# Expert FFN: the early low-part weight split of each following job moves from VectorE to GpSimd, with adjusted waits on the shared split counter

A Trainium2 kernel in raw Bass, reviewed for correctness before it was run.

## The reference

~~~python
import jax
import jax.numpy as jnp
from jax import lax
import numpy as np
D_MODEL = 1024
BATCH = 1
SEQ = 256
DEPTH = 2
D_GROUP = D_MODEL // 4
HEAD_DIM = 64
N_GROUP_HEADS = D_GROUP // HEAD_DIM
RWKV_LORA_DECAY = 64
RWKV_LORA_AAA = 64
RWKV_LORA_GATE = 128
RWKV_LN_EPS = 64e-5
DILATED_PATTERNS = ((128, 1), (512, 4), (2048, 16))
MLA_Q_RANK = D_MODEL // 4
MLA_KV_RANK = D_MODEL // 8
MLA_NOPE_DIM = 64
MLA_ROPE_DIM = 32
MLA_V_DIM = D_GROUP // N_GROUP_HEADS
HGRN_CHUNK = 16
D_FF = 2816
N_EXPERTS = 8
TOP_K = 2
D_FF_EXPERT = 3584
ROPE_THETA = 10000.0
RMS_EPS = 1e-6
ATTN_BLOCK = 128
NEG_INF = -1e30
RWKV_COLS = (D_GROUP, D_GROUP, D_GROUP, RWKV_LORA_DECAY, RWKV_LORA_AAA, RWKV_LORA_GATE)
N_RWKV_COLS = sum(RWKV_COLS)
N_DIL_COLS = 3 * D_GROUP
MLA_COLS = (MLA_Q_RANK, MLA_KV_RANK, MLA_ROPE_DIM)
N_MLA_COLS = sum(MLA_COLS)
N_HGRN_COLS = 4 * D_GROUP
MIXER_COLS = (N_RWKV_COLS, N_DIL_COLS, N_MLA_COLS, N_HGRN_COLS)
N_IN_COLS = sum(MIXER_COLS)
N_DENSE_LAYERS = (DEPTH + 1) // 2
N_MOE_LAYERS = DEPTH // 2
kernel_name = 'hybrid_rwkv7_dilated_mla_hgrn2_moe'
def split_cols(a, sizes):
    out, start = [], 0
    for s in sizes:
        out.append(a[..., start:start + s])
        start += s
    return out
def rms_norm(x, w):
    xf = x.astype(jnp.float32)
    y = xf * lax.rsqrt(jnp.mean(xf * xf, axis=-1, keepdims=True) + RMS_EPS)
    return (y * w).astype(x.dtype)
def rope_tables(positions, dim):
    inv_freq = 1.0 / (ROPE_THETA ** (jnp.arange(0, dim, 2, dtype=jnp.float32) / dim))
    ang = positions.astype(jnp.float32)[..., None] * inv_freq
    return jnp.cos(ang), jnp.sin(ang)
def apply_rope(x, cos, sin):
    half = x.shape[-1] // 2
    x1 = x[..., :half].astype(jnp.float32)
    x2 = x[..., half:].astype(jnp.float32)
    c, s = cos[:, None], sin[:, None]
    return jnp.concatenate([x1 * c - x2 * s, x2 * c + x1 * s], axis=-1).astype(x.dtype)
def to_heads(t, n_heads):
    b, s, _ = t.shape
    return t.reshape(b, s, n_heads, -1).transpose(0, 2, 1, 3)
def token_shift(a, mu):
    prev = jnp.pad(a, ((0, 0), (1, 0), (0, 0)))[:, :-1]
    return a + (prev - a) * mu
def rwkv7_time_mix(cols, mu, w0, w2, a0, a2, g2, k_k, k_a, r_k, ln_w, ln_b):
    b_, t_, _ = cols.shape
    h_, n_ = N_GROUP_HEADS, HEAD_DIM
    r, k, v, xw, xa, xg = split_cols(token_shift(cols, mu), RWKV_COLS)
    w = -jax.nn.softplus(-(w0 + jnp.tanh(xw) @ w2).astype(jnp.float32)) - 0.5
    decay = jnp.exp(-jnp.exp(w))
    a = jax.nn.sigmoid((a0 + xa @ a2).astype(jnp.float32))
    g = (jax.nn.sigmoid(xg) @ g2).astype(jnp.float32)
    heads = lambda t: t.reshape(b_, t_, h_, n_)
    kk = heads((k * k_k).astype(jnp.float32))
    kk = kk / jnp.maximum(jnp.sqrt(jnp.sum(kk * kk, axis=-1, keepdims=True)), 1e-12)
    k = k.astype(jnp.float32) * (1.0 + (a - 1.0) * k_a)
    r_h, k_h, v_h = heads(r.astype(jnp.float32)), heads(k), heads(v.astype(jnp.float32))
    w_h, a_h = heads(decay), heads(a)
    def step(state, inp):
        r_t, w_t, k_t, v_t, kk_t, a_t = inp
        s_kk = jnp.einsum('bhvk,bhk->bhv', state, kk_t)
        state = (state * w_t[:, :, None, :]
                 - s_kk[..., None] * (kk_t * a_t)[:, :, None, :]
                 + v_t[..., None] * k_t[:, :, None, :])
        return state, jnp.einsum('bhvk,bhk->bhv', state, r_t)
    xs = tuple(jnp.moveaxis(t, 1, 0) for t in (r_h, w_h, k_h, v_h, kk, a_h))
    s0 = jnp.zeros((b_, h_, n_, n_), jnp.float32)
    _, y = lax.scan(step, s0, xs)
    y = jnp.moveaxis(y, 0, 1)
    mean = jnp.mean(y, axis=-1, keepdims=True)
    var = jnp.mean((y - mean) ** 2, axis=-1, keepdims=True)
    y = ((y - mean) * lax.rsqrt(var + RWKV_LN_EPS)).reshape(b_, t_, D_GROUP) * ln_w + ln_b
    bonus = jnp.sum(r_h * k_h * r_k.reshape(h_, n_), axis=-1, keepdims=True) * v_h
    y = y + bonus.reshape(b_, t_, D_GROUP)
    return (y * g).astype(cols.dtype)
def banded_causal_attention(q, k, v, span):
    *lead, l_, hd = q.shape
    blk = span
    nb = -(-l_ // blk)
    pad = nb * blk - l_
    padw = [(0, 0)] * len(lead) + [(0, pad), (0, 0)]
    q, k, v = (jnp.pad(t, padw).reshape(*lead, nb, blk, hd) for t in (q, k, v))
    def with_prev(t):
        prev = jnp.concatenate([jnp.zeros_like(t[..., :1, :, :]), t[..., :-1, :, :]], axis=-3)
        return jnp.concatenate([prev, t], axis=-2)
    kb, vb = with_prev(k), with_prev(v).astype(jnp.float32)
    s = jnp.einsum('...qd,...kd->...qk', q, kb).astype(jnp.float32) * (hd ** -0.5)
    dist = (jnp.arange(blk)[:, None] + blk) - jnp.arange(2 * blk)[None, :]
    in_band = (dist >= 0) & (dist <= span)
    after_start = (jnp.arange(nb)[:, None, None] > 0) | (jnp.arange(2 * blk)[None, None, :] >= blk)
    s = jnp.where(in_band & after_start, s, NEG_INF)
    m = jnp.max(s, axis=-1, keepdims=True)
    p = jnp.exp(s - m)
    den = jnp.sum(p, axis=-1, keepdims=True)
    o = jnp.einsum('...qk,...kd->...qd', p, vb) / den
    lse = (m + jnp.log(den))[..., 0]
    o = o.reshape(*lead, nb * blk, hd)[..., :l_, :]
    lse = lse.reshape(*lead, nb * blk)[..., :l_]
    return o, lse
def dilated_attention(q, k, v):
    b_, h_, t_, hd = q.shape
    outs, lses = [], []
    for window, dil in DILATED_PATTERNS:
        l_ = t_ // dil
        def fold(a):
            return a.reshape(b_, h_, l_, dil, hd).swapaxes(2, 3)
        o, lse = banded_causal_attention(fold(q), fold(k), fold(v), window // dil)
        outs.append(o.swapaxes(2, 3).reshape(b_, h_, t_, hd))
        lses.append(lse.swapaxes(2, 3).reshape(b_, h_, t_))
    weights = jax.nn.softmax(jnp.stack(lses), axis=0)
    return jnp.sum(weights[..., None] * jnp.stack(outs), axis=0)
def blocked_causal_attention(q, k, v):
    b_, h_, t_, dq = q.shape
    nb = t_ // ATTN_BLOCK
    qb = jnp.moveaxis(q.reshape(b_, h_, nb, ATTN_BLOCK, dq), 2, 0)
    vf = v.astype(jnp.float32)
    kpos = jnp.arange(t_)
    scale = dq ** -0.5
    def attend(args):
        q_blk, blk_idx = args
        s = jnp.einsum('bhqd,bhkd->bhqk', q_blk, k).astype(jnp.float32) * scale
        qpos = blk_idx * ATTN_BLOCK + jnp.arange(ATTN_BLOCK)
        s = jnp.where(kpos[None, :] <= qpos[:, None], s, NEG_INF)
        return jnp.einsum('bhqk,bhkd->bhqd', jax.nn.softmax(s, axis=-1), vf)
    o = lax.map(attend, (qb, jnp.arange(nb)))
    return jnp.moveaxis(o, 0, 2).reshape(b_, h_, t_, v.shape[-1])
def mla_attention(cols, q_norm, w_uq, kv_norm, w_ukv, cos_r, sin_r):
    b_, t_, _ = cols.shape
    h_ = N_GROUP_HEADS
    c_q, c_kv, k_rope = split_cols(cols, MLA_COLS)
    q = to_heads(rms_norm(c_q, q_norm) @ w_uq, h_)
    kv = to_heads(rms_norm(c_kv, kv_norm) @ w_ukv, h_)
    q_nope, q_rope = q[..., :MLA_NOPE_DIM], q[..., MLA_NOPE_DIM:]
    k_nope, v = kv[..., :MLA_NOPE_DIM], kv[..., MLA_NOPE_DIM:]
    q_rope = apply_rope(q_rope, cos_r, sin_r)
    k_rope = apply_rope(k_rope[:, None], cos_r, sin_r)
    qf = jnp.concatenate([q_nope, q_rope], axis=-1)
    kf = jnp.concatenate([k_nope, jnp.broadcast_to(k_rope, (b_, h_, t_, MLA_ROPE_DIM))], axis=-1)
    o = blocked_causal_attention(qf, kf, v)
    return o.transpose(0, 2, 1, 3).reshape(b_, t_, h_ * MLA_V_DIM).astype(cols.dtype)
def gated_linear_recurrence_chunked(q, k, v, log_f):
    b_, h_, t_, dk = q.shape
    dv = v.shape[-1]
    c_ = HGRN_CHUNK
    n_ = t_ // c_
    q, k, v, log_f = (t.reshape(b_, h_, n_, c_, t.shape[-1]) for t in (q, k, v, log_f))
    b = jnp.cumsum(log_f, axis=3)
    b_end = b[:, :, :, c_ - 1:]
    causal = jnp.tril(jnp.ones((c_, c_), dtype=bool))[:, :, None]
    diff = b[:, :, :, :, None, :] - b[:, :, :, None, :, :]
    intra_decay = jnp.exp(jnp.where(causal, diff, NEG_INF))
    scores = jnp.einsum('bhnck,bhnsk,bhncsk->bhncs', q, k, intra_decay)
    o_intra = jnp.einsum('bhncs,bhnsv->bhncv', scores, v)
    chunk_update = jnp.einsum('bhnsk,bhnsv->bhnkv', k * jnp.exp(b_end - b), v)
    chunk_decay = jnp.exp(b_end[:, :, :, 0])
    def step(state, inp):
        upd, dec = inp
        return state * dec[..., None] + upd, state
    s0 = jnp.zeros((b_, h_, dk, dv), q.dtype)
    _, s_start = lax.scan(step, s0, (jnp.moveaxis(chunk_update, 2, 0), jnp.moveaxis(chunk_decay, 2, 0)))
    o_inter = jnp.einsum('bhnck,nbhkv->bhncv', q * jnp.exp(b), s_start)
    return (o_intra + o_inter).reshape(b_, h_, t_, dv)
def hgrn2_mixer(cols, lower_bound, g_norm):
    b_, t_, _ = cols.shape
    h_, n_ = N_GROUP_HEADS, HEAD_DIM
    q, f, i, g = split_cols(cols, (D_GROUP,) * 4)
    heads = lambda t: to_heads(t, h_).astype(jnp.float32)
    z = heads(f)
    lb = lower_bound.astype(jnp.float32).reshape(h_, n_)[:, None, :]
    forget = lb + (1.0 - lb) * jax.nn.sigmoid(z)
    log_f = jnp.log(forget)
    k = 1.0 - forget
    o = gated_linear_recurrence_chunked(heads(jax.nn.silu(q)), k, heads(i), log_f)
    o = o * lax.rsqrt(jnp.mean(o * o, axis=-1, keepdims=True) + RMS_EPS)
    o = o.transpose(0, 2, 1, 3).reshape(b_, t_, D_GROUP) * g_norm
    return (o * jax.nn.silu(g)).astype(cols.dtype)
def swiglu(h, w1, w3, w2):
    return (jax.nn.silu(h @ w1) * (h @ w3)) @ w2
def moe_swiglu(h, w_router, w1, w3, w2):
    logits = (h @ w_router).astype(jnp.float32)
    top_v, top_i = lax.top_k(logits, TOP_K)
    gates = jax.nn.softmax(top_v, axis=-1)
    combine = jnp.sum(jax.nn.one_hot(top_i, N_EXPERTS, dtype=jnp.float32) * gates[..., None], axis=-2)
    out = jnp.zeros_like(h)
    for e in range(N_EXPERTS):
        out = out + combine[..., e:e + 1].astype(h.dtype) * swiglu(h, w1[e], w3[e], w2[e])
    return out
def setup_inputs(seed: int = 0) -> dict:
    key = jax.random.key(seed)
    keys = jax.random.split(key, 40)
    counter = [0]
    def nxt():
        kk = keys[counter[0]]
        counter[0] += 1
        return kk
    def nrm(shape, scale):
        return scale * jax.random.normal(nxt(), shape, jnp.float32)
    def gain(shape):
        return 1.0 + 0.02 * jax.random.normal(nxt(), shape, jnp.float32)
    x = nrm((BATCH, SEQ, D_MODEL), 1.0)
    positions = (jax.random.randint(nxt(), (BATCH, 1), 0, SEQ, dtype=jnp.int32)
                 + jnp.arange(SEQ, dtype=jnp.int32)[None, :])
    return {
        'x': x,
        'positions': positions,
        'mix_norm': gain((DEPTH, D_MODEL)),
        'w_in': nrm((DEPTH, D_MODEL, N_IN_COLS), D_MODEL ** -0.5),
        'w_out': nrm((DEPTH, D_MODEL, D_MODEL), D_MODEL ** -0.5),
        'rwkv_mu': jax.random.uniform(nxt(), (DEPTH, N_RWKV_COLS), jnp.float32),
        'rwkv_w0': nrm((DEPTH, D_GROUP), 0.5) - 1.0,
        'rwkv_w2': nrm((DEPTH, RWKV_LORA_DECAY, D_GROUP), 0.5 * RWKV_LORA_DECAY ** -0.5),
        'rwkv_a0': nrm((DEPTH, D_GROUP), 0.1),
        'rwkv_a2': nrm((DEPTH, RWKV_LORA_AAA, D_GROUP), RWKV_LORA_AAA ** -0.5),
        'rwkv_g2': nrm((DEPTH, RWKV_LORA_GATE, D_GROUP), RWKV_LORA_GATE ** -0.5),
        'rwkv_k_k': nrm((DEPTH, D_GROUP), 0.05) + 0.85,
        'rwkv_k_a': gain((DEPTH, D_GROUP)),
        'rwkv_r_k': nrm((DEPTH, D_GROUP), 0.1),
        'rwkv_ln_w': gain((DEPTH, D_GROUP)),
        'rwkv_ln_b': nrm((DEPTH, D_GROUP), 0.02),
        'mla_q_norm': gain((DEPTH, MLA_Q_RANK)),
        'mla_w_uq': nrm((DEPTH, MLA_Q_RANK, N_GROUP_HEADS * (MLA_NOPE_DIM + MLA_ROPE_DIM)), MLA_Q_RANK ** -0.5),
        'mla_kv_norm': gain((DEPTH, MLA_KV_RANK)),
        'mla_w_ukv': nrm((DEPTH, MLA_KV_RANK, N_GROUP_HEADS * (MLA_NOPE_DIM + MLA_V_DIM)), MLA_KV_RANK ** -0.5),
        'hgrn_lb_logits': nrm((DEPTH, D_GROUP), 1.0),
        'hgrn_g_norm': gain((DEPTH, D_GROUP)),
        'ffn_norm': gain((DEPTH, D_MODEL)),
        'ffn_w1': nrm((N_DENSE_LAYERS, D_MODEL, D_FF), D_MODEL ** -0.5),
        'ffn_w3': nrm((N_DENSE_LAYERS, D_MODEL, D_FF), D_MODEL ** -0.5),
        'ffn_w2': nrm((N_DENSE_LAYERS, D_FF, D_MODEL), D_FF ** -0.5),
        'moe_router': nrm((N_MOE_LAYERS, D_MODEL, N_EXPERTS), D_MODEL ** -0.5),
        'moe_w1': nrm((N_MOE_LAYERS, N_EXPERTS, D_MODEL, D_FF_EXPERT), D_MODEL ** -0.5),
        'moe_w3': nrm((N_MOE_LAYERS, N_EXPERTS, D_MODEL, D_FF_EXPERT), D_MODEL ** -0.5),
        'moe_w2': nrm((N_MOE_LAYERS, N_EXPERTS, D_FF_EXPERT, D_MODEL), D_FF_EXPERT ** -0.5),
        'final_norm': gain((D_MODEL,)),
    }
def reference(x, positions, mix_norm, w_in, w_out, rwkv_mu, rwkv_w0, rwkv_w2, rwkv_a0, rwkv_a2,
              rwkv_g2, rwkv_k_k, rwkv_k_a, rwkv_r_k, rwkv_ln_w, rwkv_ln_b, mla_q_norm, mla_w_uq,
              mla_kv_norm, mla_w_ukv, hgrn_lb_logits, hgrn_g_norm, ffn_norm, ffn_w1, ffn_w3, ffn_w2,
              moe_router, moe_w1, moe_w3, moe_w2, final_norm):
    b_, t_, _ = x.shape
    cos_d, sin_d = rope_tables(positions, HEAD_DIM)
    cos_m, sin_m = rope_tables(positions, MLA_ROPE_DIM)
    lb_sm = jax.nn.softmax(hgrn_lb_logits.astype(jnp.float32), axis=0)
    lower_bounds = jnp.cumsum(lb_sm, axis=0) - lb_sm[0]
    for layer in range(DEPTH):
        h = rms_norm(x, mix_norm[layer])
        c_rwkv, c_dil, c_mla, c_hgrn = split_cols(h @ w_in[layer], MIXER_COLS)
        y_a = rwkv7_time_mix(c_rwkv, rwkv_mu[layer], rwkv_w0[layer], rwkv_w2[layer], rwkv_a0[layer],
                             rwkv_a2[layer], rwkv_g2[layer], rwkv_k_k[layer], rwkv_k_a[layer],
                             rwkv_r_k[layer], rwkv_ln_w[layer], rwkv_ln_b[layer])
        q_d, k_d, v_d = (to_heads(t, N_GROUP_HEADS) for t in split_cols(c_dil, (D_GROUP,) * 3))
        y_b = dilated_attention(apply_rope(q_d, cos_d, sin_d), apply_rope(k_d, cos_d, sin_d), v_d)
        y_b = y_b.transpose(0, 2, 1, 3).reshape(b_, t_, D_GROUP).astype(x.dtype)
        y_c = mla_attention(c_mla, mla_q_norm[layer], mla_w_uq[layer], mla_kv_norm[layer],
                            mla_w_ukv[layer], cos_m, sin_m)
        y_d = hgrn2_mixer(c_hgrn, lower_bounds[layer], hgrn_g_norm[layer])
        x = x + jnp.concatenate([y_a, y_b, y_c, y_d], axis=-1) @ w_out[layer]
        h = rms_norm(x, ffn_norm[layer])
        if layer % 2 == 0:
            j = layer // 2
            x = x + swiglu(h, ffn_w1[j], ffn_w3[j], ffn_w2[j])
        else:
            j = layer // 2
            x = x + moe_swiglu(h, moe_router[j], moe_w1[j], moe_w3[j], moe_w2[j])
    return rms_norm(x, final_norm)
_drawn_inputs = setup_inputs
def setup_inputs(seed=0):
    import zlib
    import numpy as np
    out = dict(_drawn_inputs(seed))
    spreads = {}
    factors = {'rwkv_k_k': 42.177,
     'rwkv_ln_b': 10.634,
     'mla_q_norm': 3.992,
     'mla_kv_norm': 4.609,
     'hgrn_g_norm': 11.633,
     'final_norm': 21.464,
     'rwkv_a0': 2.845,
     'rwkv_k_a': 5.832,
     'rwkv_ln_w': 8.0,
     'ffn_norm': 3.291}
    for name, (base, spread) in spreads.items():
        noise = np.random.default_rng([zlib.crc32(name.encode()), seed]).standard_normal(out[name].shape)
        drawn = base * np.exp(spread * noise) if base else spread * noise
        out[name] = jnp.asarray(drawn.astype(out[name].dtype))
    for name, factor in factors.items():
        out[name] = (out[name] * factor).astype(out[name].dtype)
    return out
~~~

## The kernel before

This version passed the check below.

Parts that the change does not touch are left out, as marked.

~~~python
from contextlib import ExitStack
import numpy as np
import concourse.bass as bass
from concourse import mybir
F32 = mybir.dt.float32
F32R = mybir.dt.float32r
I32 = mybir.dt.int32
U32 = mybir.dt.uint32
BF16 = mybir.dt.bfloat16
ALU = mybir.AluOpType
ACT = mybir.ActivationFunctionType
AX = mybir.AxisListType
P = 128
D = 1024
T = 256
DEPTH = 2
KT = D // P
TT = T // P
G = D // 4
GT = G // P
HD = 64
NH = G // HD
NM = NH * TT
UQ = 96
FF = 2816
FE = 3584
NE = 8
C = P
MAXJOBS = 16
RWKV_EPS = 64e-5
RMS_EPS = 1e-6
DECAY = float(np.exp(np.float32(-0.5)))
NEG = -1e30
ROUND = 1.5 * 2.0 ** 23
TURN = (6.28125, 0.0019340515136718750, 1.2556659146e-06)
LEVELS = 7
UNITS = [(0, 256, False), (256, 256, False), (512, 256, False), (768, 256, False),
# ... lines 38 to 40 left out
NU = len(UNITS)
J_R, J_K, J_V, J_X, J_HQ, J_HF, J_HI, J_HG, J_DQ, J_DK, J_DV, J_CQ, J_CKV, J_KR = \
    0, 2, 4, 6, 8, 10, 12, 14, 16, 18, 20, 22, 24, 25
NO = 4
LU = NU + NO
RING_M = 4
SLOTS = 7
ORDER = (4, 5, 6, 1, 2, 3, 0)
STAGE = 8 * T
PARAMS = [("mix_norm", 8), ("rwkv_mu", 8), ("rwkv_w0", 2), ("rwkv_a0", 2), ("rwkv_k_k", 2), ("rwkv_k_a", 2),
# ... lines 51 to 57 left out
NPAR = _at + KT
# ... lines 59 to 64 left out
NCONST = _at
NFIRST = CCOL["blk"][0]
def constants():
    c = np.zeros((P, NCONST), np.float32)
    def put(name, a):
        at, n = CCOL[name]
        a = np.asarray(a, np.float32)
        c[:a.shape[0], at:at + n] = a.reshape(a.shape[0], n)
    i = np.arange(P)
    put("id", np.eye(P))
# ... lines 75 to 111 left out
def program(nc, A, out):
    ctx = ExitStack()
    with ctx:
        mixer = ExitStack()
        def sb(name, shape, dt=F32, where=ctx):
            return where.enter_context(nc.sbuf_tensor(name, shape, dt))
# ... lines 118 to 120 left out
        def sem(name):
            if name not in sems:
                sems[name] = ctx.enter_context(nc.semaphore(name))
# ... lines 124 to 145 left out
        job_x, job_y = (nc.dram_tensor(n, (MAXJOBS * C, D), F32).ap() for n in ("job_x", "job_y"))
# ... lines 147 to 180 left out
        SW, SA, CS, CP, KK, KM, WT, WI, GG, BN = range(10)
        def pair(buf, at):
            return buf[:, at:at + 2].rearrange("p s a (b c) -> p (s a b) c", c=P)
        atm, btm, ctm, dtm = (pair(rw, 2 * i) for i in range(4))
        xin = proj[:, 0:4].rearrange("p a (b c) -> p (a b) c", c=P)
# ... lines 186 to 191 left out
        mixer.close()
        ring2 = sb("ring2", [P, SLOTS - RING_M, KT, T])
        wh = sb("wh", [P, 4, 8 * T], F32R)
        wl = sb("wl", [P, 4, 8 * T], F32R)
        gh = sb("gh", [P, 2, T], F32R)
        gl = sb("gl", [P, 2, T], F32R)
# ... lines 198 to 208 left out
        bank = [ctx.enter_context(nc.psum_tensor(f"bank{i}", [P, 512], F32)) for i in range(8)]
        def cst(name, rows=P):
            at, n = CCOL[name]
            return const[0:rows, at:at + n]
        def lvl(l):
            at = CCOL["lv"][0] + l * P
            return const[:, at:at + P]
        def prm(name, layer, j, lo=0, hi=P):
            at, n = PCOL[name]
            return par[lo:hi, at + layer * n + j:at + layer * n + j + 1]
        def over(ap, n):
            return ap.unsqueeze(1).broadcast_to([ap.shape[0], n, ap.shape[1]])
        block = ctx.enter_context(nc.Block())
        CH_D, CH_E = FF // P, FE // P
        PAIRS_D, PAIRS_E = CH_D // 2, CH_E // 2
# ... lines 224 to 232 left out
        SUMS = [7] * (2 * DEPTH) + [0]
# ... lines 234 to 236 left out
        def slot_of(slot):
            return ring[:, slot] if slot < RING_M else ring2[:, slot - RING_M]
        def flat_slot(slot):
            return slot_of(slot).rearrange("p k t -> p (k t)")
        unit_loads = [len([u for u in range(LU) if u % RING_M == s]) if s < RING_M else 0 for s in range(SLOTS)]
        dense_loads = [len([i for i in range(3 * PAIRS_D) if ORDER[i % SLOTS] == s]) for s in range(SLOTS)]
        def before(phase, s):
            return [0, unit_loads[s], unit_loads[s] + dense_loads[s], 2 * unit_loads[s] + dense_loads[s]][phase]
        class Run:
            def __init__(self, pairs, moe, stages, items, before_pairs, loads, follows=False):
                self.pairs, self.moe = pairs, moe
                self.stages, self.items, self.before_pairs = stages, items, before_pairs
                self.loads = loads
                self.follows = follows
                self.parts = 1 if moe else 2
            def up(self, m, part):
                if isinstance(m, int) and m == 0:
                    if self.follows and part == 0:
                        return self.stages - 1, 3
                    return self.stages + part, part
                return self.stages + 3 * m - 1 + part, (2, 0)[part]
            def down(self, m, last=False, followed=False):
                if last:
                    return self.stages + 3 * self.pairs - 1 + followed, 2
                return self.stages + 3 * m + 4, 1
            def used(self):
                return self.stages + 3 * self.pairs
            def place(self, i):
                slot = ORDER[i % SLOTS]
                return slot, 16 * (self.loads(slot) + i // SLOTS + 1)
            def item(self, m):
                return self.items + self.parts * m
            def last_split(self, slot):
                return 1 + max(i for i in range(3 * self.pairs) if ORDER[i % SLOTS] == slot)
        dense = Run(PAIRS_D, False, 0, 0, 0, lambda s: before(1, s))
        def job(j, follows=False):
            return Run(PAIRS_E, True, 3 * PAIRS_D + 3 * PAIRS_E * j, 2 * PAIRS_D + PAIRS_E * j,
                       PAIRS_D + PAIRS_E * j, lambda s: before(3, s) + 3 * PAIRS_E // SLOTS * j, follows)
        TURNS = 4
        def up_bank(run, par, item):
            return bank[par if run.moe else 6 * par + item]
        def pe_up(pe, run, m, par, part):
            stage, buf = run.up(m, part)
            pe.wait_ge(sem("w_split"), stage + 1)
            if part == 0:
                wait(pe, "gated", run.item(m - 1))
            w = [b[:, buf].rearrange("p (k n) -> p k n", n=2 * T) for b in (wh, wl)]
            for item in range(run.parts):
                for kind in range(1 if run.moe else 2):
                    for k in range(4):
                        for n, (a, b) in enumerate(((0, 0), (0, 1), (1, 0))):
# ... lines 288 to 292 left out
                            else:
                                at = kind * T + item * P
                                ins = nc.tensor.matmul(up_bank(run, par, item)[:, kind * T:(kind + 1) * T],
                                                       w[b][:, k, at:at + P], x, **kw)
            ins.then_inc(sem("stage_used"), 1)
        def pe_turn_gated(pe, run, m):
# ... lines 299 to 304 left out
        def pe_down(pe, run, m, last=False, first=False, followed=False):
            stage, buf = run.down(m, last, followed)
            pe.wait_ge(sem("w_split"), stage + 1)
            pe.wait_ge(sem("g_split"), run.before_pairs + m + 1)
            w = [b[:, buf].rearrange("p (a n) -> p a n", a=2) for b in (wh, wl)]
            for o in range(2 if run.moe else KT):
                for a in range(2):
# ... lines 312 to 321 left out
                    ins.then_inc(sem("acc_ready"), 1)
                if last and run.moe and not followed and o == 0:
                    ins.then_inc(sem("acc_ready"), 1)
            ins.then_inc(sem("stage_used"), 1)
        def pe_steps(pe, run, j=0):
            def step(m, par, first=False):
                pe_up(pe, run, m, par, 0)
                pe_turn_gated(pe, run, m - 1)
                pe_up(pe, run, m, par, 1)
                if first:
                    wait(pe, "acc_copied", 2 * j)
                pe_down(pe, run, m - 1, first=first)
            n = run.pairs - 1
            if run.moe:
                step(1, 1, True)
                with pe.Fori(0, n // 2) as i:
                    step(2 * i + 2, 0)
                    step(2 * i + 3, 1)
                return
            with pe.Fori(0, n // 2) as i:
                step(2 * i + 1, 1)
                step(2 * i + 2, 0)
            if n % 2:
                step(n, 1)
        def zero_acc(banks_):
            for b in banks_:
                nc.tensor.matmul(bank[b][:], zeros[:, 0:P], zeros[:, P:P + 512], start=True, stop=True)
        def split_high(act, run, i, buf, used=None):
            stage = run.stages + i
            wait(act, "stage_used", stage - 2 if used is None else used)
            slot, n = run.place(i)
            act.wait_ge(sem(f"w_ready{slot}"), n)
            nc.scalar.activation(wh[:, buf], flat_slot(slot), ACT.Copy).then_inc(sem("w_high"), 1)
        def split_low(dve, run, i, buf, used=None):
            dve.wait_ge(sem("w_high"), run.stages + i + 1)
            nc.vector.tensor_tensor(wl[:, buf], flat_slot(run.place(i)[0]), wh[:, buf].bitcast(F32), ALU.subtract
                                    ).then_inc(sem("w_split"), 1)
        def splitter(eng, fn, run):
            def up(m, part):
                early = run.follows and m == part == 0
                i = -1 if early else part if m == 0 else 3 * m - 1 + part
                fn(eng, run, i, run.up(m, part)[1], run.stages - 3 * run.pairs + 1 if early else None)
            def down(m, last=False, followed=False):
                i = 3 * run.pairs - 1 + followed if last else 3 * m + 4
                fn(eng, run, i, run.down(m, last, followed)[1], run.used() - 3 if followed else None)
            return up, down
        def act_split(act, run):
            return splitter(act, split_high, run)
        def act_silu(act, run, m, par):
            for item in range(run.parts):
                act.wait_ge(sem("stage_used"), run.up(m, 1)[0] + 1)
                wait(act, "gated", run.item(m - 1) + item + 1)
                nc.scalar.activation(silu[:, item], up_bank(run, par, item)[:, 0:T], ACT.Silu, bias=cst("zero")
                                     ).then_inc(sem("silu_done"), 1)
        def act_gated_high(act, run, m):
            if run.moe:
                act.wait_ge(sem("g_turned"), run.before_pairs - PAIRS_D + m + 1)
                o, i = gh[:, :, 0:C], bank[TURNS][:, 0:2 * C].rearrange("p (a c) -> p a c", c=C)
            else:
                act.wait_ge(sem("gated"), run.item(m) + 2)
                o, i = gh[:], gate[:]
            prev = run.stages if isinstance(m, int) and m == 0 else run.down(m - 1)[0] + 1
            wait(act, "stage_used", prev)
            nc.scalar.activation(o, i, ACT.Copy).then_inc(sem("g_high"), 1)
        def act_start(act, run):
            up, down = act_split(act, run)
            up(1, 1)
# ... lines 389 to 409 left out
        def dve_gated_low(dve, run, m):
# ... lines 411 to 413 left out
            else:
                o, i, h = gl[:], gate[:], gh[:]
            nc.vector.tensor_tensor(o, i, h.bitcast(F32), ALU.subtract).then_inc(sem("g_split"), 1)
        def dve_start(dve, run):
            up, down = splitter(dve, split_low, run)
            up(1, 1)
            dve_gate(dve, run, 0, 0)
            down(0)
        def dve_steps(dve, run):
            up, down = splitter(dve, split_low, run)
            for m in range(1, run.pairs - 1):
                dve_gated_low(dve, run, m - 1)
# ... lines 426 to 429 left out
        def dve_end_a(dve, run, followed=False):
            m, par = run.pairs - 1, (run.pairs - 1) % 2
            dve_gated_low(dve, run, m - 1)
            splitter(dve, split_low, run)[1](m, True, followed)
            dve_gate(dve, run, m, par)
        def pe_ffn_dense(pe):
# ... lines 436 to 454 left out
        def dve_split_x(dve, n, halves=(0, 1)):
            for half in halves:
                hv = slice(4 * half, 4 * half + 4)
                dve.wait_ge(sem("x_high"), n + half + 1)
                nc.vector.tensor_tensor(xl[:, hv], hT[:, hv], xh[:, hv].bitcast(F32), ALU.subtract
                                        ).then_inc(sem("x_split"), 1)
        def dve_ffn_dense(dve, tt_):
# ... lines 462 to 472 left out
        def unit_weights(u):
            n = UNITS[u][1]
            return flat_slot(u % RING_M)[:, 0:KT * n].rearrange("p (k n) -> p k n", n=n)
        def unit_columns(u):
            return P if u == NU - 1 else T
# ... lines 478 to 483 left out
        def dve_unit_split(dve, layer, u, part):
            slot, n = u % RING_M, unit_columns(u)
            dve.wait_ge(sem("unit_high"), 2 * (layer * NU + u) + part + 1)
            nc.vector.tensor_tensor(ml[:, part, :, 0:n], unit_weights(u)[:, 4 * part:4 * part + 4, 0:n],
                                    mh[:, part, :, 0:n].bitcast(F32), ALU.subtract).then_inc(sem("unit_split"), 1)
        def pe_unit_half(pe, layer, u, part, o, lhs_is_weight):
            pe.wait_ge(sem("unit_split"), 2 * (layer * NU + u) + part + 1)
# ... lines 491 to 508 left out
        def dve_out_split(dve, layer, q):
            part, u = q // NO, NU + q % NO
            dve.wait_ge(sem("out_high"), 2 * NO * layer + q + 1)
            o, h = (b[:, q % 2].rearrange("p (a c) t -> p a c t", a=2) for b in (ol, oh))
            nc.vector.tensor_tensor(o, out_half(ring[:, u % RING_M], part), h.bitcast(F32), ALU.subtract
                                    ).then_inc(sem("out_split"), 1)
        def pe_out_half(pe, layer, q):
# ... lines 516 to 529 left out
        for _n, _w in (("logit", 16), ("top", 16), ("idx", 16), ("oh1", 16), ("oh2", 16), ("sel", 16), ("e", 2),
                       ("gate", 4), ("slot", 4), ("pos", 16), ("cnt", 8), ("blk", 8), ("cum", 8), ("start", 8),
                       ("tmp", 16), ("job", MAXJOBS + 2)):
            rtc[_n] = (_c, _w)
            _c += _w
        assert _c <= T
        def R(name, i=0, n=None):
            at, w = rtc[name]
            return rt[:, at + i:at + (w if n is None else i + n)]
        def choice(name):
            return R(name).rearrange("p (t i) -> p i t", i=2)
# ... lines 541 to 555 left out
        LAST_BANKS = ((5, 6), (0, 1))
        def hrows():
            return wide[:].rearrange("p (a b) t -> p a (b t)", a=TT)
        def pe_moe(pe, mm, turn):
# ... lines 560 to 599 left out
            gather_first()
            run = job(0)
            pe.wait_ge(sem("xm_copied"), 4)
            pe.wait_ge(sem("x_split"), x_before(1, 2) + 2)
# ... lines 604 to 607 left out
            with pe.Fori(1, n_jobs) as j:
                run, nxt = job(j - 1), job(j, True)
                pe_turn_gated(pe, run, last)
                gather(j)
                pe_down(pe, run, last, True, followed=True)
                pe.wait_ge(sem("x_split"), x_before(1, 2) + 2 * j + 1)
                pe_up(pe, nxt, 0, 0, 0)
                pe.wait_ge(sem("x_split"), x_before(1, 2) + 2 * j + 2)
                pe_up(pe, nxt, 0, 0, 1)
                pe_steps(pe, nxt, j)
            j = last_job(pe)
            run = job(j)
            pe_turn_gated(pe, run, last)
            pe.wait_ge(sem("sel_built"), 2)
# ... lines 622 to 630 left out
        def act_moe(act, copy, f):
# ... lines 632 to 645 left out
            def acc(j):
                act.wait_ge(sem("stage_used"), job(j).used())
                act.wait_ge(sem("y_stored"), 16 * j + 16)
                for half in range(2):
                    nc.scalar.copy(yj[:, half * 512:(half + 1) * 512], bank[2 + half][:]).then_inc(sem("acc_copied"), 1)
            last = PAIRS_E - 1
            gathered(0)
            act_start(act, job(0))
            act_steps(act, job(0))
            n_jobs = jobs_of(act)
            with act.Fori(1, n_jobs) as j:
                run, nxt = job(j - 1), job(j, True)
                up, down = act_split(act, nxt)
                up(0, 0)
                act_end_a(act, run, True)
# ... lines 661 to 664 left out
                acc(j - 1)
                act_start(act, nxt)
                act_steps(act, nxt)
            j = last_job(act)
            run = job(j)
            act_end_a(act, run)
            act_gated_high(act, run, last)
# ... lines 672 to 674 left out
            for half in range(2):
                if half == 0:
                    act.wait_ge(sem("acc_ready"), NO)
                else:
                    act.wait_ge(sem("stage_used"), run.used())
                nc.scalar.activation(y_part(0, half), acc_half(half), ACT.Copy
                                     ).then_inc(sem("last_high"), 1)
# ... lines 682 to 685 left out
        def dve_moe(dve, settle, tt_, ts, stt, recip):
# ... lines 687 to 693 left out
            for tt in range(TT):
                ts(R("oh1", tt * NE, NE), iota8, R("idx", tt * 8, 1), None, ALU.is_equal)
                ts(R("oh2", tt * NE, NE), iota8, R("idx", tt * 8 + 1, 1), None, ALU.is_equal)
                tt_(R("e", tt, 1), R("top", tt * 8 + 1, 1), R("top", tt * 8, 1), ALU.subtract,
                    "gate_logit" if tt else "dve_chain")
            tt_(R("sel"), R("oh1"), R("oh2"), ALU.add, "sel_ready")
# ... lines 700 to 712 left out
            settle(nc.vector.tensor_tensor_scan(R("cum"), cst("ones")[:, 0:NE], R("blk"), 0.0, ALU.mult, ALU.add))
            tt_(R("start"), R("cum"), R("blk"), ALU.subtract)
            ts(R("start"), R("start"), float(C), None, ALU.mult)
            def by_tile(name):
# ... lines 717 to 722 left out
            def gathered(j):
                for half in range(2):
                    dve.wait_ge(sem("x_high"), x_before(1, 2) + 2 * j + half + 1)
                    hv = slice(4 * half, 4 * half + 4)
                    nc.vector.tensor_tensor(xl[:, hv, 0:C], bank[5 + half][:].rearrange("p (k c) -> p k c", c=C),
                                            xh[:, hv, 0:C].bitcast(F32), ALU.subtract).then_inc(sem("x_split"), 1)
            last = PAIRS_E - 1
            for i in range(2):
                settle(nc.vector.tensor_tensor(hit[:, i], cst("iota").unsqueeze(1).broadcast_to([P, TT, C]),
                                               choice("slot")[:, i].unsqueeze(2).broadcast_to([P, TT, C]), ALU.is_equal))
            settle(nc.vector.tensor_tensor(sel[:], hit[:, 0], hit[:, 1], ALU.add), "sel_built")
            gates()
            iota16 = cst("iota")[:, 0:MAXJOBS]
            ts(R("job", 0, MAXJOBS), iota16, R("cum", 0, 1), None, ALU.is_ge)
            for e in range(1, NE):
                stt(R("job", 0, MAXJOBS), iota16, R("cum", e, 1), R("job", 0, MAXJOBS), ALU.is_ge, ALU.add)
            settle(nc.vector.tensor_copy(R("job", MAXJOBS, 1), R("cum", NE - 1, 1)))
            ts(R("job", MAXJOBS + 1, 1), R("cum", NE - 1, 1), -1.0, None, ALU.add)
            settle(nc.vector.tensor_copy(jt[:, 0:MAXJOBS + 2], R("job")), "jobs_ready")
            gathered(0)
            dve_start(dve, job(0))
            ts(R("tmp", 0, 1), R("job", MAXJOBS + 1, 1), -float(C), None, ALU.mult)
            ts(R("tmp", 4, 4), R("slot"), R("tmp", 0, 1), None, ALU.add)
            in_last = R("tmp", 4, 4).rearrange("p (t i) -> p i t", i=2)
            for i in range(2):
                settle(nc.vector.tensor_tensor(hit[:, i], cst("iota").unsqueeze(1).broadcast_to([P, TT, C]),
                                               in_last[:, i].unsqueeze(2).broadcast_to([P, TT, C]), ALU.is_equal))
            settle(nc.vector.tensor_tensor(sel[:], hit[:, 0], hit[:, 1], ALU.add), "sel_built")
            ts(R("tmp", 4, 4), R("tmp", 4, 4), 0.0, None, ALU.is_ge)
            tt_(R("tmp", 4, 4), R("tmp", 4, 4), R("gate"), ALU.mult)
            tt_(R("tmp", 8, TT), in_last[:, 0], in_last[:, 1], ALU.add)
            dve_steps(dve, job(0))
            n_jobs = jobs_of(dve)
            with dve.Fori(1, n_jobs) as j:
                run, nxt = job(j - 1), job(j, True)
                up, down = splitter(dve, split_low, nxt)
                up(0, 0)
                dve_end_a(dve, run, True)
                dve_gated_low(dve, run, last)
                gathered(j)
                up(0, 1)
                up(1, 0)
                up(1, 1)
                dve_gate(dve, nxt, 0, 0)
                down(0)
                dve_steps(dve, nxt)
            j = last_job(dve)
            run = job(j)
            dve_end_a(dve, run)
            dve_gated_low(dve, run, last)
            for half in range(2):
                dve.wait_ge(sem("last_high"), half + 2)
                nc.vector.tensor_tensor(y_part(1, half), acc_half(half), y_part(0, half).bitcast(F32), ALU.subtract
                                        ).then_inc(sem("last_low"), 1)
            dve.wait_ge(sem("fin_in"), 16)
            dve.wait_ge(sem("rows_summed"), 2 * TT)
            for tt in range(TT):
                for half in range(2):
                    dve.wait_ge(sem("rows_scattered"), 3 + 4 * half + tt)
                    x = xtok()[:, tt, half * 512:(half + 1) * 512]
                    stt(x, bank[LAST_BANKS[tt][half]][:], R("tmp", 8 + tt, 1), x, ALU.mult, ALU.add,
                        "rows_added" if half else "dve_chain")
            for tt in range(TT):
                dve.wait_ge(sem("std_ready"), 2 * DEPTH + tt + 1)
                recip(ssq[:, tt:tt + 1], ssq[:, tt:tt + 1])
                stt(hrows()[:, tt], xtok()[:, tt], ssq[:, tt:tt + 1], fin, ALU.mult, ALU.mult, "out_ready")
        def pool_moe(pool, settle):
            pool.wait_ge(sem("zero_filled"), 16)
            pool.wait_ge(sem("h_copied"), 4)
            pool.wait_ge(sem("slots_ready"), 1)
            for tt in range(TT):
                for i in range(2):
                    pool.indirect_dma_start(job_x, bass.IndirectOffsetOnAxis(ap=sidx[:, 2 * tt + i:2 * tt + i + 1], axis=0),
                                            hrows()[:, tt], None).then_inc(sem("rows_placed"), 16)
            pool.wait_ge(sem("rows_placed"), 32 * TT)
            def load(j):
                pool.dma_start(xrow[:], job_x[bass.ds(j * C, C), :]).then_inc(sem("x_loaded"), 16)
            def store(j):
                pool.wait_ge(sem("acc_copied"), 2 * j + 2)
                pool.dma_start(job_y[bass.ds(j * C, C), :], yj[:]).then_inc(sem("y_stored"), 16)
            pool.dma_start(fin, A["final_norm"].rearrange("(a d) -> a d", a=1).broadcast_to([P, D])
                           ).then_inc(sem("fin_in"), 16)
            n_jobs = jobs_of(pool)
            with pool.Fori(1, n_jobs) as j:
                pool.wait_ge(sem("gathered"), 2 * j)
                load(j)
                store(j - 1)
            j = last_job(pool)
            pool.wait_ge(sem("y_stored"), 16 * j + 16)
            settle(nc.gpsimd.tensor_tensor(ssq[:], R("gate", 0, TT), R("gate", 0, TT), ALU.mult))
            for tt in range(TT):
                for i in range(2):
                    pool.indirect_dma_start(yrow(tt, i), None, job_y,
                                            bass.IndirectOffsetOnAxis(ap=sidx[:, 2 * tt + i:2 * tt + i + 1], axis=0)
                                            ).then_inc(sem("y_rows"), 16)
            pool.wait_ge(sem("y_rows"), 32 * TT)
            for tt in range(TT):
                for i in range(2):
                    y = yrow(tt, i)
                    settle(nc.gpsimd.tensor_scalar(y, y, choice("gate")[:, i, tt:tt + 1], None, ALU.mult))
                    settle(nc.gpsimd.tensor_tensor(xtok()[:, tt], xtok()[:, tt], y, ALU.add), "rows_summed")
        @block.sync
        def _(sp):
            def load(slot, dst, src):
                sp.dma_start(dst, src).then_inc(sem(f"w_ready{slot}"), 16)
            def mixer_unit(layer, u):
                slot = u % RING_M
                if u < NU - 1:
                    load(slot, flat_slot(slot), A["w_in"][layer, u])
                elif u == NU - 1:
                    load(slot, flat_slot(slot)[:, 0:KT * UNITS[u][1]], A["w_in_end"][layer])
                else:
                    load(slot, flat_slot(slot), A["w_out"][layer, u - NU])
            def stages(run, w, row, at, after_mixer=0):
                for i in at:
                    slot, _ = run.place(i)
                    if after_mixer and i < SLOTS:
                        last = last_unit(slot) if slot < RING_M else NU
                        sp.wait_ge(sem("out_used"), 2 * NO * (after_mixer - 1) + NO + last - NU + 1)
                    else:
                        sp.wait_ge(sem("w_split"), run.stages + i - SLOTS + 1)
                    load(slot, flat_slot(slot), w[bass.ds(row + i * P, P), :])
            sp.dma_start(const[:, 0:NFIRST], A["const"][:, 0:NFIRST]).then_inc(sem("first_in"), 16)
            for b in range(4):
                sp.dma_start(proj[:, 0:KT].rearrange("p (a b) t -> p a (b t)", a=TT)[:, :, b * T:(b + 1) * T],
                             A["x"][0].rearrange("(a p) d -> p a d", p=P)[:, :, b * T:(b + 1) * T]
                             ).then_inc(sem(f"x_in{b}"), 16)
            for layer in range(DEPTH):
                for u in range(LU):
                    slot = u % RING_M
                    if u >= RING_M:
                        sp.wait_ge(sem("unit_used"), layer * NU + u - RING_M + 1)
                    elif layer:
                        sp.wait_ge(sem("w_split"), dense.last_split(slot))
                    mixer_unit(layer, u)
                    if layer == 0 and u == 1:
                        sp.dma_start(const[:, NFIRST:NCONST], A["const"][:, NFIRST:NCONST]).then_inc(sem("const_in"), 16)
                if layer == 0:
                    stages(dense, A["ffn_w"], 0, range(3 * PAIRS_D), 1)
            def expert(i):
                return sp.value_load(jt[0:1, bass.ds(i, 1)], min_val=0, max_val=NE - 1) * (3 * PAIRS_E * P)
            end = 3 * PAIRS_E - 1
            stages(job(0), A["moe_w"], 0, range(end), 2)
            n_jobs = jobs_of(sp)
            with sp.Fori(1, n_jobs) as j:
                row, prev = expert(j), expert(j - 1)
                run = job(j)
                slot, _ = run.place(-1)
                sp.wait_ge(sem("w_split"), run.stages - SLOTS)
                load(slot, flat_slot(slot), A["moe_w"][bass.ds(row, P), :])
                slot, _ = run.place(0)
                sp.wait_ge(sem("w_split"), run.stages - SLOTS + 1)
                load(slot, flat_slot(slot), A["moe_w"][bass.ds(prev + end * P, P), :])
                stages(run, A["moe_w"], row, range(1, end))
            j = last_job(sp)
            stages(job(j), A["moe_w"], expert(j), (end,))
            for tt in range(TT):
                sp.wait_ge(sem("out_ready"), tt + 1)
                sp.dma_start(out[0][tt * P:(tt + 1) * P, :], hrows()[:, tt]).then_inc(sem("out_stored"), 16)
            sp.wait_ge(sem("out_stored"), 16 * TT)
        @block.gpsimd
        def _(pool):
            settle = own(pool, "pool_chain")
            pool.dma_start(posi, A["positions"].broadcast_to([P, T])).then_inc(sem("pos_in"), 16)
            pool.wait_ge(sem("w_ready2"), 16)
            pool.dma_start(lora[0:HD], A["rwkv_w2"].rearrange("l r g -> r l g")).then_inc(sem("small_in"), 16)
            pool.dma_start(lora[HD:P], A["rwkv_a2"].rearrange("l r g -> r l g")).then_inc(sem("small_in"), 16)
            pool.dma_start(g2[:], A["rwkv_g2"].rearrange("l r g -> r l g")).then_inc(sem("small_in"), 16)
            pool.dma_start(router[:], A["moe_router"][0].rearrange("(k p) e -> p k e", p=P)
                           ).then_inc(sem("small_in"), 16)
            def mla_weights(layer):
                pool.dma_start(wuq[:], A["mla_w_uq"][layer].rearrange("(k p) n -> p k n", p=P)
                               ).then_inc(sem("mla_w_in"), 16)
                pool.dma_start(wukv[:].rearrange("p h n -> p (h n)"), A["mla_w_ukv"][layer]
                               ).then_inc(sem("mla_w_in"), 16)
            mla_weights(0)
            pool.wait_ge(sem("omlb_ready"), 1)
            for layer in range(DEPTH):
                if layer:
                    pool.wait_ge(sem("mla_v_ready"), layer)
                    mla_weights(layer)
                pool.wait_ge(sem("hsig_ready"), 3 * layer + 3)
                fq = proj[:, J_HQ:J_HQ + 2].rearrange("p a t -> p (a t)")
                ff = proj[:, J_HF:J_HF + 2].rearrange("p a t -> p (a t)")
                fg = proj[:, J_HG:J_HG + 2].rearrange("p a t -> p (a t)")
                flat = hs[:].rearrange("p a b -> p (a b)")
                sf, sq = flat[:, 0:2 * T], flat[:, 2 * T:4 * T]
                sgt = hx[:].rearrange("p a b -> p (a b)")
                settle(nc.gpsimd.tensor_tensor(fq, fq, sq, ALU.mult))
                settle(nc.gpsimd.tensor_tensor(fg, fg, sgt, ALU.mult))
                for j in range(GT):
                    c = layer * GT + j
                    settle(nc.gpsimd.tensor_scalar(ff[:, j * T:(j + 1) * T], sf[:, j * T:(j + 1) * T],
                                                   omlb[:, c:c + 1], lbc[:, c:c + 1], ALU.mult, ALU.add))
                settle(nc.gpsimd.tensor_scalar(hk[:, 0], ff, -1.0, 1.0, ALU.mult, ALU.add), "hgrn_level")
                ends = ff
                for l in range(LEVELS + 1):
                    n = 1 << l
                    new, old = l % 2, (l + 1) % 2
                    if l == 0:
                        settle(nc.gpsimd.tensor_tensor(hq[:, 0], fq, ff, ALU.mult), "hgrn_level")
                        continue
                    half = n // 2
# ... lines 926 to 933 left out
                    else:
                        pool.wait_ge(sem("hgrn_scored"), layer * 16 + 2)
                    nxt = hend[:, GT * T - 2 * nb:GT * T - nb]
                    e1 = ev[:, :, 0:1].broadcast_to([P, nb, half])
                    e2 = ev[:, :, 1:2].broadcast_to([P, nb, half])
                    settle(nc.gpsimd.tensor_tensor(qn[:, :, 1], qo[:, :, 1], e1, ALU.mult))
                    settle(nc.gpsimd.tensor_copy(qn[:, :, 0], qo[:, :, 0]))
                    settle(nc.gpsimd.tensor_tensor(kn[:, :, 0], ko[:, :, 0], e2, ALU.mult))
                    settle(nc.gpsimd.tensor_tensor(nxt, ev[:, :, 0], ev[:, :, 1], ALU.mult))
                    settle(nc.gpsimd.tensor_copy(kn[:, :, 1], ko[:, :, 1]), "hgrn_level")
                    ends = nxt
                if layer == 0:
                    settle(nc.gpsimd.memset(xrow[:], 0.0))
                    for rows_, sig in ((job_x, "zero_filled"), (job_y, "y_stored")):
                        pool.dma_start(rows_.rearrange("(j p) d -> p j d", p=C),
                                       xrow[:].unsqueeze(1).broadcast_to([P, MAXJOBS, D])).then_inc(sem(sig), 16)
                pool.wait_ge(sem("chunk_masked"), 4 * layer + 1)
                for l in range(1, LEVELS):
                    for half in range(2):
                        if l > 1:
                            pool.wait_ge(sem("mx_ready"), 12 * layer + 2 * (l - 2) + half + 1)
                        hv = slice(4 * half, 4 * half + 4)
                        settle(nc.gpsimd.tensor_tensor(mtm[:, hv], atm[:, hv], over(lvl(l), 4), ALU.mult), "level_masked")
            pool_moe(pool, settle)
        @block.tensor
        def _(pe):
# ... lines 960 to 1007 left out
            for layer in range(DEPTH):
# ... lines 1009 to 1044 left out
                for u, (early, late) in ((9, (1, 2)), (10, (3, 4)), (11, (5, 6)), (12, (7, None))):
# ... lines 1046 to 1050 left out
                    if u == 9:
                        pe.wait_ge(sem("unit_copied"), nth(NU, 9))
                        pe.wait_ge(sem("sig_ready"), nth(5, 4))
                        for i, at in enumerate((J_DQ, J_DK)):
                            mm(bank[2 + i][:], cst("r64"), proj[:, at:at + 2].rearrange("p a t -> p (a t)"),
                               sig="partner_ready")
                pe.wait_ge(sem("hgrn_level"), nth(9, 8))
# ... lines 1058 to 1138 left out
                SCORES, TURNED, ATTENDED = (4, 4, 4, 4, 0, 7, 0, 0), (5, 1), (1, 7)
# ... lines 1140 to 1780 left out
NAMES = ["x", "positions", "rwkv_w2", "rwkv_a2", "rwkv_g2", "mla_w_uq", "mla_w_ukv", "moe_router", "final_norm"]
def parameters(inputs):
    rows = [np.asarray(inputs[n]).reshape(-1, P) for n, _ in PARAMS] + [np.asarray(inputs["final_norm"]).reshape(-1, P)]
    return np.ascontiguousarray(np.concatenate(rows).T)
def column_tiles(w, at, n):
    w = np.asarray(w)[..., at:at + n]
    w = w.reshape(*w.shape[:-2], KT, P, n)
# ... lines 1788 to 1810 left out
def kernel(**inputs):
# ... lines 1812 to 1818 left out
    aps = {n[3:]: nc.dram_tensor(n, a.shape, mybir.dt.from_np(a.dtype), kind="ExternalInput").ap()
           for n, a in arrays.items()}
    out = nc.dram_tensor("out", (1, T, D), F32, kind="ExternalOutput").ap()
# ... lines 1822 to 1825 left out
~~~

## The change

At each change of expert job, VectorE also computes the low part of the next job's first weight stage, while GpSimd is mostly idle. The change gives that one subtraction per job to GpSimd, placed between the load of the job's rows and the store of the previous job's result. GpSimd waits for ScalarE's high part and raises the same `w_split` counter. VectorE waits for both increments before it continues with the new job, and the sync queue's reuse of that ring slot waits for one more count.

~~~diff
--- before.py
+++ after.py
@@ -351,8 +351,12 @@
             wait(act, "stage_used", stage - 2 if used is None else used)
             slot, n = run.place(i)
             act.wait_ge(sem(f"w_ready{slot}"), n)
             nc.scalar.activation(wh[:, buf], flat_slot(slot), ACT.Copy).then_inc(sem("w_high"), 1)
+        def split_low_pool(pool, run, i, buf, used=None):
+            pool.wait_ge(sem("w_high"), run.stages + i + 1)
+            nc.gpsimd.tensor_tensor(wl[:, buf], flat_slot(run.place(i)[0]), wh[:, buf].bitcast(F32), ALU.subtract
+                                    ).then_inc(sem("w_split"), 1)
         def split_low(dve, run, i, buf, used=None):
             dve.wait_ge(sem("w_high"), run.stages + i + 1)
             nc.vector.tensor_tensor(wl[:, buf], flat_slot(run.place(i)[0]), wh[:, buf].bitcast(F32), ALU.subtract
                                     ).then_inc(sem("w_split"), 1)
@@ -755,12 +759,12 @@
             n_jobs = jobs_of(dve)
             with dve.Fori(1, n_jobs) as j:
                 run, nxt = job(j - 1), job(j, True)
                 up, down = splitter(dve, split_low, nxt)
-                up(0, 0)
                 dve_end_a(dve, run, True)
                 dve_gated_low(dve, run, last)
                 gathered(j)
+                dve.wait_ge(sem("w_split"), nxt.stages + 1)
                 up(0, 1)
                 up(1, 0)
                 up(1, 1)
                 dve_gate(dve, nxt, 0, 0)
@@ -805,8 +809,9 @@
             n_jobs = jobs_of(pool)
             with pool.Fori(1, n_jobs) as j:
                 pool.wait_ge(sem("gathered"), 2 * j)
                 load(j)
+                splitter(pool, split_low_pool, job(j, True))[0](0, 0)
                 store(j - 1)
             j = last_job(pool)
             pool.wait_ge(sem("y_stored"), 16 * j + 16)
             settle(nc.gpsimd.tensor_tensor(ssq[:], R("gate", 0, TT), R("gate", 0, TT), ALU.mult))
@@ -832,16 +837,16 @@
                 elif u == NU - 1:
                     load(slot, flat_slot(slot)[:, 0:KT * UNITS[u][1]], A["w_in_end"][layer])
                 else:
                     load(slot, flat_slot(slot), A["w_out"][layer, u - NU])
-            def stages(run, w, row, at, after_mixer=0):
+            def stages(run, w, row, at, after_mixer=0, paired=None):
                 for i in at:
                     slot, _ = run.place(i)
                     if after_mixer and i < SLOTS:
                         last = last_unit(slot) if slot < RING_M else NU
                         sp.wait_ge(sem("out_used"), 2 * NO * (after_mixer - 1) + NO + last - NU + 1)
                     else:
-                        sp.wait_ge(sem("w_split"), run.stages + i - SLOTS + 1)
+                        sp.wait_ge(sem("w_split"), run.stages + i - SLOTS + 1 + (i == paired))
                     load(slot, flat_slot(slot), w[bass.ds(row + i * P, P), :])
             sp.dma_start(const[:, 0:NFIRST], A["const"][:, 0:NFIRST]).then_inc(sem("first_in"), 16)
             for b in range(4):
                 sp.dma_start(proj[:, 0:KT].rearrange("p (a b) t -> p a (b t)", a=TT)[:, :, b * T:(b + 1) * T],
@@ -872,9 +877,9 @@
                 load(slot, flat_slot(slot), A["moe_w"][bass.ds(row, P), :])
                 slot, _ = run.place(0)
                 sp.wait_ge(sem("w_split"), run.stages - SLOTS + 1)
                 load(slot, flat_slot(slot), A["moe_w"][bass.ds(prev + end * P, P), :])
-                stages(run, A["moe_w"], row, range(1, end))
+                stages(run, A["moe_w"], row, range(1, end), paired=SLOTS - 1)
             j = last_job(sp)
             stages(job(j), A["moe_w"], expert(j), (end,))
             for tt in range(TT):
                 sp.wait_ge(sem("out_ready"), tt + 1)
~~~

## The check

The check is the build for the chip, then a run in the instruction-level simulator with its race detector on. The run must end, and the outputs must be finite and agree with the reference within bounds. The ways it can end:

A. it passes
B. a data race: two accesses to the same memory (SBUF, PSUM or DRAM) that nothing orders, a PSUM bank conflict among them
C. a semaphore race: a wait that different increments can meet, or an increment or clear that is not ordered with a wait and can change what the wait sees
D. deadlock or hang: instructions wait on each other for ever, whether the build finds the cycle, the simulator stops, or the run times out
E. NaN or inf turns up in an output or on the way
F. wrong values: finite, but they differ from the reference by more than the check allows
G. a read of memory that was never written or still holds another tile's data, or an access out of bounds
H. the build refuses the kernel: no space, an operand or instruction that the hardware rules do not allow, or a check of the builder such as low-precision accumulation
I. the chip stops the program with an error

## The review, before the run

Numbers for j=1. `PAIRS_D`=11 and `PAIRS_E`=14, so `job(0).stages`=33 and `nxt.stages`=75. The early split is stage 74 (buffer 3). The previous job's last down is stage 75 (buffer 2). The preceding VectorE splits, i=38, 39 and 40, are stages 71, 72 and 73.

**w_split, now raised by two engines (riskiest).**
- Before, VectorE made every increment in order, so `w_split >= s+1` meant that stage s was split.
- Now GpSimd adds stage 74's increment after one wait only: `pool.wait_ge(sem("w_high"), run.stages + i + 1)`, that is `w_high` >= 75.

After that increment:
- Pair 74/75 may land in either order. PE first waits for 76 in `pe_down(... followed=True)`, then for 75 in `pe_up(pe, nxt, 0, 0, 0)`, so both are in. Safe.
- VectorE's `dve.wait_ge(sem("w_split"), nxt.stages + 1)` stops stage 76 from standing in for GpSimd. Safe.
- SP i=6 reuses slot `ORDER[6]`=0, which GpSimd reads. With `paired` it waits for 76. i=7 also waits for 76. Safe.

Before that increment, the question is what puts GpSimd's increment after VectorE's for 71, 72 and 73.
- ScalarE's high split for stage 73 waits `stage_used` >= 71. This proves use only through stage 70.
- The early high split then waits only `run.stages - 3 * run.pairs + 1` = 34, long since met.
- `act_end_a` comes after `up(0, 0)`, so its waits do not help.
- GpSimd's `gathered` wait concerns the previous job's gather.

So no chain of waits orders VectorE's increments 72, 73 and 74 before GpSimd's.

PE waits for 72 in `pe_up(13,0)`, 73 in `pe_up(13,1)` and 74 in `pe_down(12)`. SP waits for 72, 73 and 74 at i=3, 4 and 5. Each can be met by GpSimd's increment in place of VectorE's last one. PE could then read an unfinished `wl` buffer, or SP could overwrite a ring slot that VectorE still reads. `paired` repairs only i=6. Waits in later jobs repeat this.

**Likely timing.** By the Trainium skill's GPSIMD Engine Reference, a two-input fp32 operation of 2048 elements takes about 4.5 µs on GpSimd against 2.3 µs on VectorE. GpSimd also starts after one more ScalarE pass. Its increment should therefore come after VectorE's stage 73, and values should come out right. That is timing and not ordering, so a detector that checks whether different increments can meet a wait should object.

**wl[:, 3].** Only the early stage uses it. ScalarE waits for the previous early use before it rewrites `wh[:, 3]`, and GpSimd follows ScalarE through `w_high`. PE reads it after both increments. Safe.

**Ring slot 0.** ScalarE waits `w_ready0`, and GpSimd inherits that through `w_high`. Reuse is covered by `paired`. Safe.

**Deadlock.** `load(j)` is issued before the split, so `gather(j)` can go on. ScalarE's early split precedes everything that needs GpSimd's increment. `store(j-1)` is not needed before `acc(j)`, which ScalarE reaches one job later. There is no cycle.

**Counts.** One GpSimd increment replaces one VectorE increment over the same `Fori(1, n_jobs)`, so totals are unchanged. Job 0 has no early stage.

**Operands and numerics.** All operands are SBUF, [128, 2048], with the same dtypes and the same subtraction, so no PSUM reaches GpSimd. A refusal of float32r output on GpSimd is a small risk. Sharing SBUF ports with VectorE costs time only.

**Least trust:** the lone `w_high` wait in `split_low_pool`, against PE's and SP's waits for the three VectorE stages just before it. Waiting also for `w_split >= run.stages - 1` before the subtraction, or using a separate semaphore, would close it.

Chances: A 25, B 8, C 57, D 2, E 1, F 2, G 1, H 3, I 1.

Forecast: C.

## The result

The version failed with a semaphore race.

~~~text
SemaphoreRace: Pool (I-1093) increments semaphore 115:w_split from 74 to 75 and is not ordered after SP (I-8965)'s wait for it >= 72, which can be met by DVE (I-8543) (incremented it to 72) and also by this update: on hardware the wait may pass after either.
~~~

## The repair

A later version passed the same check. Against the failing version:

~~~diff
--- before.py
+++ after.py
@@ -348,18 +348,19 @@
                 nc.tensor.matmul(bank[b][:], zeros[:, 0:P], zeros[:, P:P + 512], start=True, stop=True)
         def split_high(act, run, i, buf, used=None):
             stage = run.stages + i
             wait(act, "stage_used", stage - 2 if used is None else used)
             slot, n = run.place(i)
             act.wait_ge(sem(f"w_ready{slot}"), n)
             nc.scalar.activation(wh[:, buf], flat_slot(slot), ACT.Copy).then_inc(sem("w_high"), 1)
         def split_low_pool(pool, run, i, buf, used=None):
             pool.wait_ge(sem("w_high"), run.stages + i + 1)
+            pool.wait_ge(sem("w_split"), run.stages + i)
             nc.gpsimd.tensor_tensor(wl[:, buf], flat_slot(run.place(i)[0]), wh[:, buf].bitcast(F32), ALU.subtract
                                     ).then_inc(sem("w_split"), 1)
         def split_low(dve, run, i, buf, used=None):
             dve.wait_ge(sem("w_high"), run.stages + i + 1)
             nc.vector.tensor_tensor(wl[:, buf], flat_slot(run.place(i)[0]), wh[:, buf].bitcast(F32), ALU.subtract
                                     ).then_inc(sem("w_split"), 1)
         def splitter(eng, fn, run):
             def up(m, part):
                 early = run.follows and m == part == 0
~~~

## Why

**The fault.** Two engines now raise one counter, and nothing orders GpSimd's increment behind VectorE's three increments before it. In `split_low_pool` the only wait is `pool.wait_ge(sem("w_high"), run.stages + i + 1)`. The update is `.then_inc(sem("w_split"), 1)`. PE's waits, and SP's apart from the `paired` one, still read `w_split >= s+1` as "stage s is split". That held because VectorE made every increment in program order.

**The arithmetic.** `PAIRS_D` is 11 and `PAIRS_E` is 14, so `job(0).stages` is 33 and `job(1, True).stages` is 75. GpSimd's stage has i = -1, so it is stage 74 and should be the 75th increment. VectorE's preceding splits, i = 38, 39 and 40 of job 0, are stages 71, 72 and 73. Their increments bring the counter to 72, 73 and 74.

The wait in the message is found by counting. In `stages(run, A["moe_w"], row, range(1, end), paired=SLOTS - 1)`, the wait on the first trip asks for 75 + i - 7 + 1 = 69 + i, and one more at i = 6. That is 72 at i = 3. Job 0 on SP never asks for more than 69, and later trips ask for more than 72. So SP's wait for 72 is the one at i = 3 of trip j = 1. It guards `ORDER[3]`, slot 1, whose previous content is i = 38 of job 0, which is stage 71.

**What GpSimd's increment is known to follow.**
- ScalarE's high split of stage 73 waits for `stage_used` at 71. PE has then used stage 70, so VectorE's first 71 increments are in.
- The early high split's own wait on `stage_used` is for `run.stages - 3 * run.pairs + 1`, which is 34 and long met.
- SP loads stage 74's weights, at `run.place(-1)`, before its wait at i = 3, so that load gives no order after the wait.

GpSimd's increment may therefore bring the counter to 72, 73, 74 or 75, or to 76 if VectorE's stage 75 is counted first. In the run it came after VectorE's three, "from 74 to 75". The tool objects because the wait for 72 "can be met by DVE (I-8543) (incremented it to 72) and also by this update". With 71 VectorE increments plus GpSimd's, SP could load into slot 1 while VectorE still reads it for stage 71.

By the same count, SP's waits for 73 and 74 (i = 4 and 5) and PE's waits for 72, 73 and 74 are exposed too. The message names only one.

**The repair.** The single added line is `pool.wait_ge(sem("w_split"), run.stages + i)`, which is 74 on the first trip. Besides GpSimd, only VectorE raises the counter, and it does so in order. So when this wait passes, stages 71 to 73 are split, whether or not VectorE has already added stage 75. GpSimd's increment can no longer serve any wait for 74 or less. This is a cure: it adds the missing order between the engines and does not merely hide the report. The formula moves with `run.stages`, so it holds on every trip.

The failing version already handled the pair of stages 74 and 75, whose increments may land either way round. VectorE waits for `nxt.stages + 1`, SP's i = 6 waits one count more through `paired`, and PE waits for 76 in `pe_down` before it waits for 75. Those lines did not cause the fault and the repair leaves them alone. The repair contains nothing unrelated.

**Not settled.** The report does not say why SP's wait was named before PE's. No values of the failing version are shown.

## On a chip

It could do harm on a chip: if GpSimd's increment came before VectorE's stage 71, SP could overwrite a ring slot under VectorE's read, or PE could multiply an unfinished `wl` buffer, giving wrong numbers with no error. This rests on the code and on the Trainium skill's page "Trainium Architecture — The Big Picture", which says engines run in parallel and synchronise only through semaphores. In the simulated run the reported increment came in its intended place, and how often a chip would reverse the order was not measured.

## The review in hindsight

The forecast was right. The deciding step asked "what puts GpSimd's increment after VectorE's for 71, 72 and 73" and followed ScalarE's waits back to `stage_used` >= 71, which covers stages only through 70. It then listed the exposed waits, SP's 72, 73 and 74 at i=3, 4 and 5 among them. The tool named the first of these, and the printed increment "from 74 to 75" agrees with the review's estimate that GpSimd's increment would in practice come after VectorE's stage 73. The suggested extra wait, `w_split >= run.stages - 1`, equals the repair's `run.stages + i` for i = -1.

One small gap: the review does not name the buffers PE might read too soon. By the same count, the waits for 72 and 73 expose `wl[:, 2]` and `wl[:, 0]`.

## What to carry to other kernels

When one increment of a shared counting semaphore moves to another engine, a wait for n no longer means by itself that the first n events happened. For the moved increment, work out the lowest value it could bring the counter to from the waits its engine really makes, then check every wait between that value and the intended one, on all engines. Here, making the new engine wait for the count just before its own restored the order towards earlier increments, because the one other engine that raises the counter does so in order; check that this holds elsewhere. Later increments need their own care, as the waits for both counts give here.
